# A change to a kernel

A Trainium2 kernel in Tile for eight cores. Each change is traced through the code before it is run; then its result is given, and at the end why.

## The inputs

From the reference program:

~~~python
D_MODEL = 1024
BATCH = 1
SEQ = 1024
DEPTH = 1
RET_HEADS = 4
RET_DK = 128
RET_DV = 256
RET_CHUNK = 128
GLA_HEADS = 4
GLA_DK = 128
GLA_DV = 256
GLA_RANK = 16
GLA_TAU = 16.0
GLA_LOG_GATE_MIN = -1.0
GLA_CHUNK = 64
SWA_Q_HEADS = 16
SWA_KV_HEADS = 4
SWA_HEAD_DIM = 64
SWA_WINDOW = 128
N_BRANCH = 3
BRANCH_WIDTH = RET_HEADS * RET_DV
D_FF = -(-8 * D_MODEL // (3 * 256)) * 256
NORM_EPS = 1e-6
GN_EPS = 1e-5
IN_SPLITS = (
    RET_HEADS * RET_DK, RET_HEADS * RET_DK, RET_HEADS * RET_DV, RET_HEADS * RET_DV,
    GLA_HEADS * GLA_DK, GLA_HEADS * GLA_DK, GLA_HEADS * GLA_DV, GLA_HEADS * GLA_DV, GLA_RANK,
    SWA_Q_HEADS * SWA_HEAD_DIM, SWA_KV_HEADS * SWA_HEAD_DIM, SWA_KV_HEADS * SWA_HEAD_DIM,
    N_BRANCH * D_MODEL,
)
D_IN = sum(IN_SPLITS)
kernel_name = "hybrid_retnet_gla_swa_gated_block"
_drawn_inputs = setup_float32
def setup_float32(seed: int = 0) -> dict:
    key = jax.random.key(0)
    ks = jax.random.split(key, 17)
    f32 = jnp.float32
    def nrm(k, shape, scale):
        return jax.random.normal(k, shape, f32) * scale
    def gain(k, n):
        return 1.0 + nrm(k, (DEPTH, n), 0.05)
    return {
        'x': nrm(ks[0], (BATCH, SEQ, D_MODEL), 1.0),
        'norm_mix_pre': gain(ks[1], D_MODEL),
        'norm_mix_post': gain(ks[2], D_MODEL),
        'w_in': nrm(ks[3], (DEPTH, D_MODEL, D_IN), D_MODEL ** -0.5),
        'ret_norm_w': gain(ks[4], RET_HEADS * RET_DV),
        'ret_norm_b': nrm(ks[5], (DEPTH, RET_HEADS * RET_DV), 0.02),
        'gla_w_alpha2': nrm(ks[6], (DEPTH, GLA_RANK, GLA_HEADS * GLA_DK), GLA_RANK ** -0.5),
        'gla_b_alpha': nrm(ks[7], (DEPTH, GLA_HEADS * GLA_DK), 0.1),
        'gla_norm_w': gain(ks[8], GLA_HEADS * GLA_DV),
        'attn_sinks': nrm(ks[9], (DEPTH, SWA_Q_HEADS), 0.5),
        'w_branch': nrm(ks[10], (DEPTH, N_BRANCH, BRANCH_WIDTH, D_MODEL), BRANCH_WIDTH ** -0.5),
        'w_out': nrm(ks[11], (DEPTH, D_MODEL, D_MODEL), D_MODEL ** -0.5),
        'norm_ffn_pre': gain(ks[12], D_MODEL),
        'norm_ffn_post': gain(ks[13], D_MODEL),
        'ffn_w_gate': nrm(ks[14], (DEPTH, D_MODEL, D_FF), D_MODEL ** -0.5),
        'ffn_w_up': nrm(ks[15], (DEPTH, D_MODEL, D_FF), D_MODEL ** -0.5),
        'ffn_w_down': nrm(ks[16], (DEPTH, D_FF, D_MODEL), D_FF ** -0.5),
    }
def setup_float32(seed=0):
    import zlib
    import numpy as np
    out = dict(_drawn_inputs(seed))
    spreads = {}
    factors = {'ret_norm_b': 4.897, 'attn_sinks': 3.247}
    for name, (base, spread) in spreads.items():
        noise = np.random.default_rng([zlib.crc32(name.encode()), seed]).standard_normal(out[name].shape)
        drawn = base * np.exp(spread * noise) if base else spread * noise
        out[name] = __import__('jax').numpy.asarray(drawn.astype(out[name].dtype))
    for name, factor in factors.items():
        out[name] = (out[name] * factor).astype(out[name].dtype)
    return out
def setup_inputs():
    return {k: jnp.asarray(v).astype(jnp.bfloat16) for k, v in setup_float32(0).items()}
~~~

## The kernel

This version passes the check below. Parts that the changes do not touch are left out, as marked.

~~~python
import math
import concourse.bass as bass
from concourse import mybir
from concourse.replica_groups import get_cc_xor_peer_info
F32 = mybir.dt.float32
BF16 = mybir.dt.bfloat16
I32 = mybir.dt.int32
U8 = mybir.dt.int8
ACT = mybir.ActivationFunctionType
ALU = mybir.AluOpType
AX = mybir.AxisListType
S = 1024
D = 1024
NT = 8
KD = 8
DFF = 2816
NF = DFF // 128
NEG = -1.0e30
GROUP = [list(range(8))]
C_GQ, C_GA, C_SQ, C_SK, C_GATE = 3072, 6144, 6160, 7184, 7696
KB = 1024
Z1 = 87 * KB
Z2 = 127 * KB
ZT = 177 * KB
TOP = 208 * KB - 160
OFF = {}
def _lay(start, items):
    for name, kb in items:
        OFF[name] = int(start)
        start += kb * KB
    return int(start)
_e = _lay(0, [("wbr0", 16), ("wbr2", 16), ("wbr1", 16), ("wout", 16), ("rcvg", 6), ("rcvs", 2),
              ("rcvl", 4), ("fin0", 1), ("fin1", 1), ("xoT", 2), ("wpost_e", 1), ("wpre2_e", 1), ("wpre2T", 0.03125), ("wpostT", 0.03125),
              ("scratch", 0.03125), ("wpost2", 1), ("fold", 0.5), ("ident", 0.25), ("ones", 0.25), ("mhalf", 0.03125),
              ("eps4", 0.03125), ("eps1", 0.03125), ("rq", 0.5), ("rb", 0.25)])
assert _e <= Z1
_lay(OFF["wout"], [("xo0", 1.25), ("xo1", 0.75), ("diag", 0.25)] + [(f"ho{i}", 0.5) for i in range(4)])
_lay(OFF["wbr1"], [("zm", 4), ("bcum", 4), ("junka", 2), ("junkv", 2)])
_e = _lay(Z1, [(f"hT{i}", 4) for i in range(4)] + [("wqk", 4), ("wvg", 8), ("wsq", 2), ("wskv", 2), ("wga", 0.5), ("wgt", 6), ("setup", 0.5)])
assert _e <= Z2
_e = _lay(Z2, [("vt", 4), ("ga_t", 4), ("gb_t", 4), ("sdec", 4), ("edec", 4), ("einv", 4),
               ("L", 8), ("P", 8), ("smask", 2), ("bias", 2), ("AT", 2), ("cmask", 0.5),
               ("sqT", 2), ("sv", 1), ("ob", 2), ("y", 2), ("qdT", 2), ("kiT", 2), ("skT", 2),
               ("msgg", 6), ("msgs", 2), ("lnw", 1.5), ("w_tmp", 1), ("dist", 1), ("dist_i", 1),
               ("ones_u", 1.5), ("w_eff", 1), ("b_eff", 0.5), ("th", 1), ("gs", 2)])
SMALL0, SMALL1 = _e, TOP
assert _e < TOP, _e
_lay(OFF["edec"], [("msgl", 4)])
_lay(OFF["AT"], [("wpre", 0.25)])
_lay(OFF["einv"], [("svT", 2)])
_lay(OFF["lnw"], [("st", 2)])
_lay(OFF["st"] + 2 * KB, [("PT", 4)])
assert OFF["PT"] + 4 * KB <= OFF["w_eff"]
_lay(OFF["smask"], [("kit", 2)])
_lay(OFF["y"], [("gaT", 2), ("alpha2", 0.25), ("ga_own", 0.25)])
_e = _lay(Z1, [(f"w{a}{i}", 8 if i < 5 else 4) for i in range(6) for a in "gu"])
assert _e <= ZT
_lay(OFF["wg0"], [("every0", 7), ("every1", 3.5), ("every2", 3.5)])
_lay(0, [(f"wd{i}", 8) for i in range(6)])
_e = _lay(ZT, [("mT", 2), ("ms", 4), ("mm2", 4), ("yw", 4), ("x1T", 2), ("x1f", 2), ("h2T", 2),
               ("hid", 5.5), ("sg", 2), ("n3", 0.03125), ("n3s", 0.0625)])
assert _e <= TOP, _e
_lay(OFF["yw"], [("ywT", 2), ("x1wT", 2)])
def input_shard_spec():
    head = ("core_b", "hbm")
    return {
        "x": (None, ("core_a", "core_b", "hbm"), None),
        "ret_norm_w": (None, head),
        "ret_norm_b": (None, head),
        "gla_norm_w": (None, head),
        "gla_w_alpha2": (None, None, head),
        "gla_b_alpha": (None, head),
        "attn_sinks": (None, ("core_a", "core_b", "hbm")),
    }
def kernel(tc, ins, outs):
    nc = tc.nc
    out = outs[0]
    pid_sp = nc.sync.partition_id()
    pid_dve = nc.vector.partition_id()
    x = ins["x"][0]
    w_in = ins["w_in"][0].rearrange("(k p) c -> p k c", p=128)
    with (
        tc.sbuf_pool(name="keep", bufs=1) as keep,
        tc.psum_pool(name="ps", bufs=1) as psp,
    ):
        small = [SMALL0]
        seen = {}
        def kt(shape, dt, name, bufs=1):
            free = math.prod(shape[1:]) * mybir.dt.size(dt)
            off = OFF.get(name, seen.get(name))
            if off is None:
                off = seen[name] = small[0]
                small[0] += -(-free // 32) * 32 * bufs
                assert small[0] <= SMALL1, (name, small[0])
            return keep.tile(shape, dt, name=name, tag=name, bufs=bufs, offset=off)
        def bank(shape, dt=F32, name="mm", tag="mm", bufs=8):
            return psp.tile(shape, dt, name=name, tag=tag, bufs=bufs)
        wbr = [None, None, None]
        ident = kt([128, 128], BF16, "ident")
        mhalf = kt([128, 8], F32, "mhalf")
        ones = kt([128, 128], BF16, "ones")
# ... lines 102 to 104 left out
        msgs = kt([128, 8, 128], BF16, "msgs")
        rcvg = kt([128, 24, 128], BF16, "rcvg")
        rcvs = kt([128, 8, 128], BF16, "rcvs")
        rcvl = kt([128, 8, 2, 128], BF16, "rcvl")
        xoT = kt([128, KD, 128], BF16, "xoT")
        wpostT = kt([128, KD], BF16, "wpostT")
        wpre2T = kt([128, KD], BF16, "wpre2T")
        wpost2 = kt([128, 512], BF16, "wpost2")
        fold = kt([128, 128], BF16, "fold")
        hT = [kt([128, NT, 2, 128], BF16, f"hT{i}") for i in range(4)]
        def h_tile(k, t):
            return hT[k // 2][:, t, k % 2, :]
        def h_half(k, half):
            return hT[k // 2][:, half * 4 : half * 4 + 4, k % 2, :]
        gaT = kt([32, NT, 128], BF16, "gaT")
        ET = mybir.EngineType
        with (
            tc.manual_schedule(engines={ET.PE, ET.Activation, ET.DVE, ET.Pool, ET.SP}),
            tc.collective(
                replica_groups=GROUP,
                shared_outs=[rcvg[:], rcvs[:], rcvl[:], gaT[:]] + [piece[:] for piece in hT],
                sems=8,
            ) as cc,
        ):
            xcut = ((0, 640), (640, D))
            xo = [kt([128, hi - lo], BF16, f"xo{h}") for h, (lo, hi) in enumerate(xcut)]
            for h, (lo, hi) in enumerate(xcut):
                nc.scalar.dma_start(out=xo[h][:], in_=x[:, lo:hi])
            def feature_tile(k):
                h = k * 128 // xcut[0][1]
                return xo[h][:, k * 128 - xcut[h][0] : (k + 1) * 128 - xcut[h][0]]
            wpre = kt([KD, 128], BF16, "wpre")
            nc.sync.dma_start(
                out=wpre[:], in_=ins["norm_mix_pre"][0].rearrange("(k p) -> k p", p=128)
            )
            wskv = kt([128, KD, 128], BF16, "wskv")
            wga = kt([128, KD, 32], BF16, "wga")
            nc.gpsimd.memset(wga[:], 0.0)
            kv_off = (pid_sp // 2) * 64
            for c in range(2):
                nc.sync.dma_start(
                    out=wskv[:, :, c * 64 : c * 64 + 64],
                    in_=w_in[:, :, bass.ds(C_SK + 256 * c + kv_off, 64)],
                )
            nc.sync.dma_start(out=wga[:, :, 0:16], in_=w_in[:, :, C_GA : C_GA + 16])
            wsq = kt([128, KD, 128], BF16, "wsq")
            nc.sync.dma_start(out=wsq[:], in_=w_in[:, :, bass.ds(C_SQ + pid_sp * 128, 128)])
            alpha2 = kt([32, 128], BF16, "alpha2")
            nc.gpsimd.memset(alpha2[:], 0.0)
            nc.sync.dma_start(out=alpha2[0:16, :], in_=ins["gla_w_alpha2"][0])
            balpha = kt([128, 1], BF16, "balpha")
            nc.sync.dma_start(out=balpha[:], in_=ins["gla_b_alpha"].rearrange("o p -> p o"))
            sink = kt([128, 2], BF16, "sink")
            nc.sync.dma_start(out=sink[:], in_=ins["attn_sinks"][0:1, :].to_broadcast([128, 2]))
            def after(ins, sent):
                tc.add_manual_dep(
                    ins.ins, sent.name,
                    mybir.DependencyInfo(
                        mybir.DependencyClass.Sync, mybir.DependencyReason.DATA
                    ),
                    reason="bulk loads behind the messages",
                )
            ones_f = kt([128, 128], BF16, "setup")
            nc.gpsimd.memset(ones_f[:], 1.0)
            nc.gpsimd.memset(mhalf[:], -0.5)
            nc.gpsimd.affine_select(
                out=ident[:], in_=ones_f[:], pattern=[[-1, 128]],
                compare_op=ALU.is_equal, fill=0.0, base=0, channel_multiplier=1,
            )
            scratch = kt([128, 1], F32, "scratch")
            nc.scalar.activation(scratch[:], ident[:, 0:1], ACT.Sqrt)
            smask = kt([128, NT, 128], BF16, "smask")
            nc.vector.memset(smask[:], 1.0)
            nc.vector.memset(smask[:, :, 0:1], 0.0)
            sv = kt([128, NT, 64], BF16, "sv")
            tab = kt([128, 7, 8], F32, "tab")
            nc.gpsimd.memset(tab[:], 0.0)
# ... lines 182 to 197 left out
            )
            warm = bank([128, 512])
            for _ in range(4):
                nc.tensor.matmul(warm[:], lhsT=ident[:], rhs=smask[:, 0:4, :], start=True, stop=True)
            wpre_f = kt([128, KD], F32, "wpre_f")
            wps = bank([128, KD], BF16)
            nc.tensor.transpose(wps[:], wpre[:], ident[0:KD, 0:KD])
            diag = kt([128, 128], BF16, "diag")
            nc.vector.reciprocal(rx[:, 4:5], rx[:, 3:4])
            nc.vector.tensor_scalar_mul(diag[:], ident[:], rx[:, 4:5])
            nc.scalar.copy(wpre_f[:], wps[:])
            incx, hos = [], []
            for i in range(4):
                ho = kt([128, 2, 128], BF16, f"ho{i}")
                for j in range(2):
                    k = 2 * i + j
                    tp = bank([128, 128])
                    nc.tensor.matmul(
                        tp[:], lhsT=feature_tile(k), rhs=diag[:], start=True, stop=True
                    )
                    if j == 0:
                        nc.vector.tensor_scalar_mul(ho[:, j, :], tp[:], wpre_f[:, k : k + 1])
                    else:
                        nc.scalar.activation(
                            ho[:, j, :], tp[:], ACT.Copy, scale=wpre_f[:, k : k + 1]
                        )
                hos.append(ho)
            def send_h(i):
                incx.append(
                    cc.remote_dma_broadcast_einops(
                        hT[i][:], hos[i][:], remote_sem=cc.sems[3 + i],
                        repeat="R p k t -> S p R k t",
                    )
                )
            send_h(0)
            send_h(1)
            gps = bank([32, 128])
            for k in range(KD):
                nc.tensor.matmul(
                    gps[:], lhsT=wga[:, k, :], rhs=hos[k // 2][:, k % 2, :],
                    start=(k == 0), stop=(k == KD - 1),
                )
            ga_own = kt([32, 128], BF16, "ga_own")
            nc.vector.tensor_copy(ga_own[:], gps[:])
            inca = cc.remote_dma_broadcast_einops(
                gaT[:], ga_own[:], remote_sem=cc.sems[7], repeat="R p t -> S p R t"
            )
            send_h(2)
            sent = nc.cur_bb.bb.instructions[-1]
            send_h(3)
            cc.wait_inc(cc.sems[7], inca, acquire=[gaT[:]])
            for i in range(4):
                cc.wait_inc(cc.sems[3 + i], incx[i], acquire=[hT[i][:]])
            base_v = (pid_sp // 4) * 3072 + 1024 + (pid_sp % 4) * 256
            wvg = kt([128, KD, 2, 256], BF16, "wvg")
            for a in range(2):
                ld = nc.sync.dma_start(
                    out=wvg[:, :, a, :], in_=w_in[:, :, bass.ds(base_v + 1024 * a, 256)]
                )
                if a == 0:
                    after(ld, sent)
            lnw = kt([128, 3, 256], BF16, "lnw")
            for i, nm in enumerate(("ret_norm_w", "ret_norm_b", "gla_norm_w")):
                nc.sync.dma_start(out=lnw[:, i, :], in_=ins[nm][0:1, :].to_broadcast([128, 256]))
            base_sp = (pid_sp // 4) * 3072 + (pid_sp % 4) * 128
            wqk = kt([128, KD, 2, 128], BF16, "wqk")
            for a in (1, 0):
                nc.sync.dma_start(
                    out=wqk[:, :, a, :], in_=w_in[:, :, bass.ds(base_sp + 512 * a, 128)]
                )
            wgt = kt([128, KD, 3, 128], BF16, "wgt")
            nc.sync.dma_start(
                out=wgt[:].rearrange("p k n c -> p k (n c)"),
                in_=w_in[:, :, bass.ds(C_GATE + pid_sp * 384, 384)],
            )
            def proj(lhs_of_k, half, m=128):
                ps = bank([m, 512])
                for k in range(KD):
                    nc.tensor.matmul(
                        ps[:].rearrange("p (a c) -> p a c", a=4), lhsT=lhs_of_k(k),
                        rhs=h_half(k, half), start=(k == 0), stop=(k == KD - 1),
                    )
                return slice(half * 512, (half + 1) * 512), ps
            for h in range(2):
                tp = bank([128, 4, 128], BF16)
                for j in range(4):
                    nc.tensor.transpose(tp[:, j, :], feature_tile(h * 4 + j), ident[:])
                nc.scalar.copy(xoT[:, h * 4 : h * 4 + 4, :], tp[:])
            nc.scalar.activation(scratch[:], ident[:, 0:1], ACT.Exp)
            nc.gpsimd.memset(ones[:], 1.0 / D)
            for c in range(2):
                fc = fold[:, c * 64 : c * 64 + 64]
                nc.gpsimd.tensor_add(fc, ident[:, 0:64], ident[:, 64:128])
                nc.gpsimd.tensor_scalar_mul(fc, fc, 1.0 / D)
            nc.gpsimd.memset(eps4[:], 4e-6)
# ... lines 293 to 300 left out
            nc.vector.tensor_copy(
                cst[:], tab[:, :, bass.ds(pid_dve, 1)].rearrange("p a o -> p (a o)")
            )
            sel_ret, sel_gla, zcap, eps_h = (cst[:, i : i + 1] for i in range(4))
# ... lines 305 to 308 left out
            nc.gpsimd.tensor_scalar_mul(nsel_ret[:], sel_ret, -1.0)
            hsel = kt([128, 2], F32, "hsel")
            nc.gpsimd.tensor_scalar_mul(hsel[:], cst[:, 0:2], 0.5)
            dist_i = kt([128, 256], I32, "dist_i")
            nc.gpsimd.iota(dist_i[:], pattern=[[-1, 256]], base=128, channel_multiplier=1)
            dist = kt([128, 256], F32, "dist")
            nc.gpsimd.tensor_copy(dist[:], dist_i[:])
            bias = kt([128, 2, 256], F32, "bias")
            for a in range(2):
                nc.gpsimd.tensor_scalar_mul(bias[:, a, :], dist[:], cst[:, 4 + a : 5 + a])
            nc.gpsimd.affine_select(
                out=bias[:], in_=bias[:], pattern=[[0, 2], [-1, 256]],
                compare_op=ALU.is_ge, fill=NEG, base=128, channel_multiplier=1,
            )
            nc.gpsimd.affine_select(
                out=bias[:], in_=bias[:], pattern=[[0, 2], [1, 256]],
                compare_op=ALU.is_ge, fill=NEG, base=-1, channel_multiplier=-1,
            )
            sink_f = kt([128, 2], F32, "sink_f")
            nc.gpsimd.tensor_copy(sink_f[:], sink[:])
            w_eff = kt([128, 256], BF16, "w_eff")
            b_eff = kt([128, 256], BF16, "b_eff")
            w_tmp = kt([128, 256], F32, "w_tmp")
            nc.gpsimd.tensor_scalar_mul(w_tmp[:], lnw[:, 0, :], hsel[:, 0:1])
            nc.gpsimd.tensor_scalar_mul(b_eff[:], lnw[:, 1, :], hsel[:, 0:1])
            cmask = kt([128, 4, 128], U8, "cmask")
            ones_u = kt([128, 4, 128], U8, "ones_u")
            nc.gpsimd.memset(ones_u[:], 1)
            nc.gpsimd.affine_select(
                out=cmask[:], in_=ones_u[:], pattern=[[0, 4], [1, 128]],
                compare_op=ALU.is_ge, fill=0.0, base=0, channel_multiplier=-1,
            )
            AT = kt([128, NT, 128], BF16, "AT")
            nc.gpsimd.memset(AT[:], 0.0)
            kps = [bank([128, 4, 128]) for _ in range(2)]
            qps = [bank([128, 4, 128]) for _ in range(2)]
            skT = kt([128, S], BF16, "skT")
            svT = kt([128, S], BF16, "svT")
            zm = kt([128, S], F32, "zm")
            def log_decay():
                for half in range(2):
                    ps = bank([128, 512])
                    sl = slice(half * 512, (half + 1) * 512)
                    nc.tensor.matmul(
                        ps[:], lhsT=alpha2[:],
                        rhs=gaT[:, half * 4 : half * 4 + 4, :].rearrange("p a c -> p (a c)"),
                        start=True, stop=True,
                    )
                    nc.vector.tensor_scalar(zm[:, sl], ps[:], zoff[:], -16.0, ALU.add, ALU.max)
                nc.scalar.activation(zm[:], zm[:], ACT.Exp, scale=-1.0)
                nc.scalar.activation(zm[:], zm[:], ACT.Ln, bias=1.0)
            for i in range(4):
                ks = (2 * i, 2 * i + 1)
                for pss, w in ((kps, wskv), (qps, wsq)):
                    for half in range(2):
                        for k in ks:
                            nc.tensor.matmul(
                                pss[half][:], lhsT=w[:, k, :], rhs=h_half(k, half),
                                start=(k == 0), stop=(k == KD - 1),
                            )
                    if i == 3 and w is wskv:
                        for half in range(2):
                            sl = slice(half * 512, (half + 1) * 512)
                            ps = kps[half][:].rearrange("p a c -> p (a c)")
                            nc.vector.tensor_copy(skT[0:64, sl], ps[0:64, :])
                            nc.scalar.copy(skT[64:128, sl], ps[0:64, :])
                        nc.vector.tensor_copy(
                            svT[64:128, 0:512], kps[0][64:128, :, :].rearrange("p a c -> p (a c)")
                        )
                if i == 0:
                    log_decay()
            def load_branch(n):
                wbr[n] = kt([128, KD, D], BF16, f"wbr{n}")
                nc.sync.dma_start(
                    out=wbr[n][:], in_=ins["w_branch"][0, n].rearrange("(k p) d -> p k d", p=128)
                )
            load_branch(2)
            load_branch(0)
            sqT = kt([128, S], BF16, "sqT")
            for half in range(2):
                sl = slice(half * 512, (half + 1) * 512)
                ps = qps[half][:].rearrange("p a c -> p (a c)")
                nc.scalar.mul(sqT[:, sl], ps, 0.125)
            nc.scalar.copy(svT[64:128, 512:S], kps[1][64:128, :, :].rearrange("p a c -> p (a c)"))
            vt = kt([128, NT, 256], BF16, "vt")
            ga_t = kt([128, NT, 256], BF16, "ga_t")
            gb_t = kt([128, NT, 256], BF16, "gb_t")
            def vg_proj(t):
                ps = bank([128, 2, 256])
                for k in range(KD):
                    nc.tensor.matmul(
                        ps[:].rearrange("p a c -> p (a c)"),
                        lhsT=h_tile(k, t),
                        rhs=wvg[:, k, :, :].rearrange("p a c -> p (a c)"),
                        start=(k == 0), stop=(k == KD - 1),
                    )
                return ps
            def vg_out(t, ps):
                nc.scalar.copy(vt[:, t, :], ps[:, 0, :])
                th = kt([128, 256], BF16, "th", bufs=2)
                nc.scalar.activation(th[:], ps[:, 1, :], ACT.Tanh, scale=0.5)
                gs = kt([128, 256], BF16, "gs", bufs=4)
                nc.vector.scalar_tensor_tensor(
                    out=gs[:], in0=th[:], scalar=1.0, in1=ps[:, 1, :],
                    op0=ALU.add, op1=ALU.mult,
                )
                nc.gpsimd.tensor_mul(ga_t[:, t, :], gs[:], w_eff[:])
                nc.gpsimd.tensor_mul(gb_t[:, t, :], gs[:], b_eff[:])
            class Window:
                def __init__(self, g):
                    self.g = g
                def scores(self):
                    g = self.g
                    self.L = kt([128, 8, 256], F32, "L")
                    self.P = kt([128, 8, 256], BF16, "P", bufs=2)
                    self.mx, self.nm, self.sm, self.es = (
                        kt([128, 8], F32, f"sw_{v}", bufs=2) for v in ("mx", "nm", "sm", "es")
                    )
                    for j2 in range(2):
                        pair = [bank([128, 2, 256]) for _ in range(2)]
                        k0s = [0 if g * 4 + j2 * 2 + jj > 0 else 128 for jj in range(2)]
                        for jj, k0 in enumerate(k0s):
                            n = g * 4 + j2 * 2 + jj
                            for a in range(2):
                                hs = slice(a * 64, a * 64 + 64)
                                nc.tensor.matmul(
                                    pair[a][:, jj, k0:], lhsT=sqT[hs, n * 128 : (n + 1) * 128],
                                    rhs=skT[hs, (n - 1) * 128 + k0 : (n + 1) * 128],
                                    start=True, stop=True,
                                )
                        for jj, k0 in enumerate(k0s):
                            for a in range(2):
                                i = 2 * (j2 * 2 + jj) + a
                                nc.vector.tensor_tensor_reduce(
                                    out=self.L[:, i, k0:], in0=pair[a][:, jj, k0:],
                                    in1=bias[:, a, k0:], scale=1.0, scalar=sink_f[:, a : a + 1],
                                    op0=ALU.add, op1=ALU.max, accum_out=self.mx[:, i : i + 1],
                                )
                        h4 = slice(j2 * 4, j2 * 4 + 4)
                        nc.vector.tensor_scalar_mul(self.nm[:, h4], self.mx[:, h4], -1.0)
                    nc.vector.tensor_sub(
                        self.es[:].rearrange("p (j a) -> p j a", a=2),
                        sink_f[:].unsqueeze(1).to_broadcast([128, 4, 2]),
                        self.mx[:].rearrange("p (j a) -> p j a", a=2),
                    )
                def exps(self, lo, hi):
                    for i in range(lo, hi):
                        k0 = 0 if self.g * 4 + i // 2 > 0 else 128
                        nc.scalar.activation(
                            self.P[:, i, k0:], self.L[:, i, k0:], ACT.Exp,
                            bias=self.nm[:, i : i + 1], accum_out=self.sm[:, i : i + 1],
                        )
                    if hi == 8:
                        nc.scalar.activation(self.es[:], self.es[:], ACT.Exp)
                def flip(self):
                    g = self.g
                    self.PT = kt([128, 8, 2, 128], BF16, "PT")
                    for j2 in range(2):
                        pt = bank([128, 4, 2, 128], BF16)
                        for i2 in range(4):
                            i = j2 * 4 + i2
                            for kb in range(2):
                                if g * 4 + i // 2 > 0 or kb == 1:
                                    nc.tensor.transpose(
                                        pt[:, i2, kb, :], self.P[:, i, kb * 128 : (kb + 1) * 128],
                                        ident[:],
                                    )
                        if g == 0 and j2 == 0:
                            nc.scalar.copy(self.PT[:, 0:2, 1, :], pt[:, 0:2, 1, :])
                            nc.scalar.copy(self.PT[:, 2:4, :, :], pt[:, 2:4, :, :])
                        else:
                            nc.scalar.copy(self.PT[:, j2 * 4 : j2 * 4 + 4, :, :], pt[:])
                def values(self):
                    g = self.g
                    po = bank([128, 8, 64])
                    for i in range(8):
                        n = g * 4 + i // 2
                        for kb in range(0 if n > 0 else 1, 2):
                            nc.tensor.matmul(
                                po[:, i, :], lhsT=self.PT[:, i, kb, :], rhs=sv[:, n - 1 + kb, :],
                                start=(kb == 0 or n == 0), stop=(kb == 1),
                            )
# ... lines 491 to 493 left out
                    nc.vector.tensor_mul(
                        self.ob[:], po[:], self.sm[:].unsqueeze(2).to_broadcast([128, 8, 64])
                    )
                def emit(self):
                    pt = bank([128, 4, 128], BF16)
                    for j in range(4):
                        nc.tensor.transpose(
                            pt[:, j, :],
                            self.ob[:, 2 * j : 2 * j + 2, :].rearrange("p a d -> p (a d)"), ident[:],
                        )
                    nc.scalar.copy(msgs[:, self.g * 4 : (self.g + 1) * 4, :], pt[:])
            nc.vector.tensor_scalar(zm[:], zm[:], -1.0 / 16.0, zcap, ALU.mult, ALU.min)
            bcum = kt([128, NT, 128], F32, "bcum")
            bflat = bcum[:].rearrange("p n c -> p (n c)")
            nc.vector.tensor_tensor_scan(
                out=bflat, data0=smask[:].rearrange("p n c -> p (n c)"),
                data1=zm[:], initial=0.0, op0=ALU.mult, op1=ALU.add,
            )
            w0, w1 = Window(0), Window(1)
            v0 = vg_proj(0)
            w0.scores()
            nc.vector.scalar_tensor_tensor(
                out=w_eff[:], in0=lnw[:, 2, :], scalar=hsel[:, 1:2], in1=w_tmp[:],
                op0=ALU.mult, op1=ALU.add,
            )
            svp = bank([128, NT, 64], BF16)
            for t in range(NT):
                nc.tensor.transpose(
                    svp[:, t, :], svT[64:128, t * 128 : (t + 1) * 128], ident[64:128, 64:128]
                )
            nc.vector.tensor_copy(sv[:], svp[:])
            vg_out(0, v0)
            w0.exps(0, 4)
            v1 = vg_proj(1)
            vg_out(1, v1)
            w0.exps(4, 8)
            mid = kt([128, NT], F32, "mid")
            nc.vector.tensor_copy(mid[:], bcum[:, :, 63])
            nc.vector.tensor_sub(
                bcum[:], bcum[:], mid[:].unsqueeze(2).to_broadcast([128, NT, 128])
            )
            fs = kt([128, NT], F32, "fs")
            nc.vector.tensor_add(fs[:, 0:7], bcum[:, 0:7, 127], mid[:, 1:8])
            v2 = vg_proj(2)
            vg_out(2, v2)
            edec = kt([128, S], F32, "edec")
            einv = kt([128, S], F32, "einv")
            v3 = vg_proj(3)
            vg_out(3, v3)
            v4 = vg_proj(4)
            vg_out(4, v4)
            w0.flip()
            nc.scalar.activation(einv[:], bflat, ACT.Exp, scale=-1.0)
            nc.scalar.activation(edec[:], bflat, ACT.Exp)
            nc.scalar.activation(fs[:, 0:7], fs[:, 0:7], ACT.Exp)
            w1.scores()
            kiT = kt([128, S], BF16, "kiT")
            qdT = kt([128, S], BF16, "qdT")
            def k_proj(half):
                sl, ps = proj(lambda k: wqk[:, k, 1, :], half)
                nc.vector.tensor_mul(kiT[:, sl], ps[:], einv[:, sl])
            def q_proj(half):
                sl, ps = proj(lambda k: wqk[:, k, 0, :], half)
                nc.vector.scalar_tensor_tensor(
                    out=qdT[:, sl], in0=ps[:], scalar=128.0 ** -0.5, in1=edec[:, sl],
                    op0=ALU.mult, op1=ALU.mult,
                )
# ... lines 561 to 567 left out
            w0.emit()
            kit = kt([128, NT, 128], BF16, "kit")
            sdec = kt([128, NT, 256], BF16, "sdec")
            msgl = kt([128, 8, 2, 128], BF16, "msgl")
            st6 = kt([128, NT, 6], F32, "st6")
            mv = kt([128, NT, 2], F32, "mv")
            rs = kt([128, NT], F32, "rs")
            nmr = kt([128, NT], F32, "nmr")
            lin = {"st": None}
            def flip_k():
                pst = bank([128, NT, 128], BF16)
                for c in range(NT):
                    nc.tensor.transpose(pst[:, c, :], kiT[:, c * 128 : (c + 1) * 128], ident[:])
                nc.vector.tensor_copy(kit[:], pst[:])
            def intra(g):
                ps = bank([128, 4, 128])
                for j in range(4):
                    sl = slice((g * 4 + j) * 128, (g * 4 + j + 1) * 128)
                    nc.tensor.matmul(
                        ps[:, j, :], lhsT=kiT[:, sl], rhs=qdT[:, sl], start=True, stop=True
                    )
                nc.vector.copy_predicated(AT[:, g * 4 : (g + 1) * 4, :], cmask[:], ps[:])
            def state(c):
                ps = bank([128, 256])
                nc.tensor.matmul(ps[:], lhsT=kit[:, c, :], rhs=vt[:, c, :], start=True, stop=True)
                st = kt([128, 256], F32, "st", bufs=2)
                if c == 0:
# ... lines 595 to 649 left out
            def head_gate(g):
                for j in range(2):
                    c, y = 2 * g + j, lin["y", g][j]
                    nc.vector.tensor_mul(y[:], y[:], ga_t[:, c, :])
                for j in range(2):
                    c, y = 2 * g + j, lin["y", g][j]
                    nc.vector.tensor_add(y[:], y[:], gb_t[:, c, :])
            def head_flip(g):
                tp = bank([128, 2, 2, 128], BF16)
                for j in range(2):
                    for b in range(2):
                        nc.tensor.transpose(
                            tp[:, j, b, :], lin["y", g][j][:, b * 128 : (b + 1) * 128], ident[:]
                        )
                nc.scalar.copy(msgl[:, 2 * g : 2 * g + 2, :, :], tp[:])
            def gates(n, half):
                _, ps = proj(lambda k: wgt[:, k, n, :], half)
                nc.scalar.activation(
                    msgg[:, half * 4 : (half + 1) * 4, n, :],
                    ps[:].rearrange("p (a c) -> p a c", a=4), ACT.Tanh, scale=0.5,
                )
            FG = [(0, 4), (4, 4), (8, 4), (12, 4), (16, 4), (20, 2)]
# ... lines 672 to 675 left out
            def load_ffn(i):
                f0, nf = FG[i]
                for d, v_, a in ((wg, vg, "g"), (wu, vu, "u")):
                    d[i] = kt([128, KD, nf * 128], BF16, f"w{a}{i}")
                    yield nc.sync.dma_start(out=d[i][:], in_=v_[:, :, f0 * 128 : (f0 + nf) * 128])
            def load_down(i):
                f0, nf = FG[i]
                wd[i] = kt([128, nf, D], BF16, f"wd{i}")
                return nc.sync.dma_start(out=wd[i][:], in_=vd[:, f0 : f0 + nf, :])
# ... lines 685 to 752 left out
            after(late[0], sent)
            cc.wait_inc(cc.sems[1], incs, acquire=[rcvs[:]])
            cc.wait_inc(cc.sems[2], incl, acquire=[rcvl[:]])
            cc.wait_inc(cc.sems[0], incg, acquire=[rcvg[:]])
        with tc.manual_schedule(engines={ET.PE, ET.Activation, ET.DVE, ET.Pool}):
            one = ident[:, 0:1]
            scratch = kt([128, 1], F32, "scratch")
            tc.keep_in_program_order(nc.scalar.activation(scratch[:], one, ACT.Sqrt))
            HT = 64
# ... lines 762 to 773 left out
            def branch(n, ps, dbs, sl):
                for j, db in enumerate(range(dbs.start, dbs.stop)):
                    for k in range(KD):
                        rhs = rcvs[:, k, sl] if n == 2 else rcvl[:, n * 4 + k // 2, k % 2, sl]
                        nc.tensor.matmul(
                            ps[:, j, :], lhsT=wbr[n][:, k, db * 128 : (db + 1) * 128], rhs=rhs,
                            start=(k == 0), stop=(k == KD - 1),
                        )
            def gated(n, ps, dbs, sl, dst):
                nc.vector.scalar_tensor_tensor(
                    out=dst, in0=rcvg[:, n * 8 + dbs.start : n * 8 + dbs.stop, sl], scalar=1.0,
                    in1=ps, op0=ALU.add, op1=ALU.mult,
                )
# ... lines 787 to 791 left out
                def gate():
                    gated(n, ps[:], dbs, row.sl, mm2[:])
                def add():
                    if n == 0:
                        nc.gpsimd.tensor_add(ms[at], ms[at], mm2[:])
                    else:
                        nc.vector.tensor_add(mT[at], ms[at], mm2[:])
                return gate, add
            class Row:
                def __init__(self, a):
                    self.a, self.sl = a, halves[a]
                def w_out(self):
                    self.y = bank([128, KD, HT])
                    for ks in (range(0, 4), range(4, KD)):
                        for db in range(KD):
                            for k in ks:
                                nc.tensor.matmul(
                                    self.y[:, db, :], lhsT=wout[:, k, db * 128 : (db + 1) * 128],
                                    rhs=mT[:, k, self.sl], start=(k == 0 and db == 0),
                                    stop=(k == KD - 1 and db == KD - 1),
                                )
                def square(self, src):
                    self.sq = kt([128, KD, HT], BF16, "sg", bufs=2)
                    nc.scalar.activation(self.sq[:], src, ACT.Square)
                def mean(self, eps):
                    ps = bank([128, HT])
                    for k in range(KD):
                        nc.tensor.matmul(
                            ps[:], lhsT=ones[:], rhs=self.sq[:, k, :],
                            start=(k == 0), stop=(k == KD - 1),
                        )
                    self.q = kt([128, HT], F32, "rq", bufs=2)
                    nc.scalar.activation(self.q[:], ps[:], ACT.Sqrt, bias=eps[:])
                def rstd(self):
                    self.r = kt([128, HT], BF16, "rb", bufs=2)
                    with nc.allow_low_precision(reason="scales a bf16 row"):
                        nc.vector.reciprocal(self.r[:], self.q[:])
                def normed(self, out, x, n):
                    nc.vector.tensor_mul(
                        out, x, self.r[:].unsqueeze(1).to_broadcast([128, n, HT])
                    )
                def weigh(self):
                    self.square(self.y[:])
                    self.yw = kt([128, KD, HT], BF16, "ywT", bufs=2)
                    nc.vector.tensor_mul(self.yw[:], self.y[:], wpost_e[:])
                def residual(self):
                    x1 = x1T[:, :, self.sl]
                    self.rstd()
                    self.normed(self.yw[:], self.yw[:], KD)
                    nc.vector.tensor_add(x1, self.yw[:], xoT[:, :, self.sl])
                    self.square(x1)
                def weigh2(self):
                    self.x1w = kt([128, KD, HT], BF16, "x1wT", bufs=2)
                    nc.vector.tensor_mul(self.x1w[:], x1T[:, :, self.sl], wpre2_e[:])
                def finish(self):
                    self.rstd()
                    for ks in (lo4, hi4):
                        self.normed(h2T[:, ks, self.sl], self.x1w[:, ks, :], 4)
# ... lines 850 to 879 left out
            class Group:
                def __init__(self, i, sl=slice(0, 128)):
                    self.i, self.sl, self.n = i, sl, sl.stop - sl.start
                    self.p = {}
# ... lines 884 to 897 left out
                def act(self):
                    f0, nf = FG[self.i]
                    sg = kt([128, 4, self.n], BF16, "sg", bufs=2)
                    nc.scalar.activation(sg[:, 0:nf, :], self.p[0][:, 0:nf, :], ACT.Silu)
                    nc.vector.tensor_mul(
                        hid[:, f0 : f0 + nf, self.sl], sg[:, 0:nf, :], self.p[1][:, 0:nf, :]
                    )
# ... lines 905 to 931 left out
                def __init__(self, row):
                    self.sl = row.sl
                    self.ps = [bank([128, hi - lo]) for lo, hi in cuts]
                    self.r = kt([128, 2], F32, "n3", bufs=2)
                    self.s = kt([128, 2], BF16, "n3s", bufs=2)
                def residual(self):
                    tp = bank([128, 4, 128], BF16)
                    for k in range(KD):
                        c = k // 4 * 64
                        nc.tensor.transpose(tp[c : c + 64, k % 4, :], x1T[:, k, self.sl], ident[:])
                    self.x1 = kt([128, 512], BF16, "x1f", bufs=2)
                    nc.scalar.copy(self.x1[:], tp[:].rearrange("p j c -> p (j c)"))
                def mm(self, fr, u):
                    lo, hi = cuts[u]
                    for f in fr:
                        for c in range(2):
                            nc.tensor.matmul(
                                self.ps[u][c * 64 : c * 64 + 64, :], lhsT=hid[:, f, self.sl],
                                rhs=wd[f // 4][:, f % 4, c * 512 + lo : c * 512 + hi],
                                start=(f == 0), stop=(f == NF - 1),
                            )
                def square(self):
                    self.yw = kt([128, 512], F32, "yw", bufs=2)
                    for u, (lo, hi) in enumerate(cuts):
                        jk = kt([128, hi - lo], BF16, "sg", bufs=2)
                        with nc.allow_low_precision(reason="partial sums enter a bf16 product"):
                            nc.scalar.activation(
                                jk[:], self.ps[u][:], ACT.Square, accum_out=self.s[:, u : u + 1]
                            )
                        nc.vector.tensor_mul(
                            self.yw[:, lo:hi], self.ps[u][:], wpost2[:, lo:hi]
                        )
                def rstd(self):
                    ms_ = bank([128, 1])
                    for u in range(2):
                        nc.tensor.matmul(
                            ms_[:], lhsT=fold[:], rhs=self.s[:, u : u + 1],
                            start=(u == 0), stop=(u == 1),
                        )
                    nc.scalar.activation(self.r[:, 0:1], ms_[:], ACT.Sqrt, bias=eps1[:])
                    nc.vector.reciprocal(self.r[:, 1:2], self.r[:, 0:1])
                def out(self, tile):
                    for u in range(2):
                        us = slice(u * 256, u * 256 + 256)
                        nc.vector.scalar_tensor_tensor(
                            out=tile[:, us], in0=self.yw[:, us], scalar=self.r[:, 1:2],
                            in1=self.x1[:, us], op0=ALU.mult, op1=ALU.add,
                        )
# ... lines 980 to 1005 left out
        ) as cc:
            for arm in tc.SwitchCoreId([ET.Pool]):
                rank = arm.logical % 8
                if rank == 0:
                    cc.wait_entry_barrier(synchronizes=[])
                    for h in range(len(sends)):
                        cc.wait_inc(cc.sems[h], 80, acquire=[every[h][:]])
                else:
                    peer = get_cc_xor_peer_info(arm.logical, rank, node_id_4=arm.node_id_4)
# ... lines 1015 to 1030 left out
~~~

## The check

Each version is built for the chip and then run in the instruction-level simulator with its race detector on. The run must end, and the outputs must be finite and agree with the reference within bounds. A version can fail by a data race, a semaphore race, a deadlock, NaN or inf, wrong values, a read of memory that it has not written, or a refusal by the build. The simulator fills memory that was never written with NaN and refuses most reads of bytes that still belong to an earlier tile. Tile gives a tile its slot at its first write; tiles of one tag take their slots in the order in which the code first writes them, while other ready work may be reordered; a deadlock over slots is found when the kernel is built.

## Change 1, to the kernel above

~~~diff
--- before.py
+++ after.py
@@ -47,7 +47,9 @@
 assert _e < TOP, _e
 _lay(OFF["edec"], [("msgl", 4)])
 _lay(OFF["AT"], [("wpre", 0.25)])
-_lay(OFF["einv"], [("svT", 2)])
+_lay(OFF["einv"], [("svT", 1), ("xkv", 1)])
+_lay(OFF["sdec"], [("kv_all", 8)])
+assert OFF["edec"] == OFF["sdec"] + 4 * KB
 _lay(OFF["lnw"], [("st", 2)])
 _lay(OFF["st"] + 2 * KB, [("PT", 4)])
 assert OFF["PT"] + 4 * KB <= OFF["w_eff"]
@@ -77,6 +79,7 @@
     out = outs[0]
     pid_sp = nc.sync.partition_id()
     pid_dve = nc.vector.partition_id()
+    pid_act = nc.scalar.partition_id()
     x = ins["x"][0]
     w_in = ins["w_in"][0].rearrange("(k p) c -> p k c", p=128)
     with (
@@ -117,13 +120,14 @@
         def h_half(k, half):
             return hT[k // 2][:, half * 4 : half * 4 + 4, k % 2, :]
         gaT = kt([32, NT, 128], BF16, "gaT")
+        kv_all = kt([128, 8, 512], BF16, "kv_all")
         ET = mybir.EngineType
         with (
             tc.manual_schedule(engines={ET.PE, ET.Activation, ET.DVE, ET.Pool, ET.SP}),
             tc.collective(
                 replica_groups=GROUP,
-                shared_outs=[rcvg[:], rcvs[:], rcvl[:], gaT[:]] + [piece[:] for piece in hT],
-                sems=8,
+                shared_outs=[rcvg[:], rcvs[:], rcvl[:], gaT[:], kv_all[:]] + [piece[:] for piece in hT],
+                sems=9,
             ) as cc,
         ):
             xcut = ((0, 640), (640, D))
@@ -137,15 +141,11 @@
             nc.sync.dma_start(
                 out=wpre[:], in_=ins["norm_mix_pre"][0].rearrange("(k p) -> k p", p=128)
             )
-            wskv = kt([128, KD, 128], BF16, "wskv")
+            wskv = kt([128, KD, 64], BF16, "wskv")
             wga = kt([128, KD, 32], BF16, "wga")
             nc.gpsimd.memset(wga[:], 0.0)
-            kv_off = (pid_sp // 2) * 64
-            for c in range(2):
-                nc.sync.dma_start(
-                    out=wskv[:, :, c * 64 : c * 64 + 64],
-                    in_=w_in[:, :, bass.ds(C_SK + 256 * c + kv_off, 64)],
-                )
+            kv_off = C_SK + (pid_sp % 2) * 256 + (pid_sp // 2) * 64
+            nc.sync.dma_start(out=wskv[:], in_=w_in[:, :, bass.ds(kv_off, 64)])
             nc.sync.dma_start(out=wga[:, :, 0:16], in_=w_in[:, :, C_GA : C_GA + 16])
             wsq = kt([128, KD, 128], BF16, "wsq")
             nc.sync.dma_start(out=wsq[:], in_=w_in[:, :, bass.ds(C_SQ + pid_sp * 128, 128)])
@@ -256,20 +256,6 @@
                 )
                 if a == 0:
                     after(ld, sent)
-            lnw = kt([128, 3, 256], BF16, "lnw")
-            for i, nm in enumerate(("ret_norm_w", "ret_norm_b", "gla_norm_w")):
-                nc.sync.dma_start(out=lnw[:, i, :], in_=ins[nm][0:1, :].to_broadcast([128, 256]))
-            base_sp = (pid_sp // 4) * 3072 + (pid_sp % 4) * 128
-            wqk = kt([128, KD, 2, 128], BF16, "wqk")
-            for a in (1, 0):
-                nc.sync.dma_start(
-                    out=wqk[:, :, a, :], in_=w_in[:, :, bass.ds(base_sp + 512 * a, 128)]
-                )
-            wgt = kt([128, KD, 3, 128], BF16, "wgt")
-            nc.sync.dma_start(
-                out=wgt[:].rearrange("p k n c -> p k (n c)"),
-                in_=w_in[:, :, bass.ds(C_GATE + pid_sp * 384, 384)],
-            )
             def proj(lhs_of_k, half, m=128):
                 ps = bank([m, 512])
                 for k in range(KD):
@@ -326,6 +312,65 @@
             )
             sink_f = kt([128, 2], F32, "sink_f")
             nc.gpsimd.tensor_copy(sink_f[:], sink[:])
+            kps = bank([128, 4, 128])
+            qps = [bank([128, 4, 128]) for _ in range(2)]
+            skT = kt([128, S], BF16, "skT")
+            svT = kt([128, 512], BF16, "svT")
+            zm = kt([128, S], F32, "zm")
+            def log_decay():
+                for half in range(2):
+                    ps = bank([128, 512])
+                    sl = slice(half * 512, (half + 1) * 512)
+                    nc.tensor.matmul(
+                        ps[:], lhsT=alpha2[:],
+                        rhs=gaT[:, half * 4 : half * 4 + 4, :].rearrange("p a c -> p (a c)"),
+                        start=True, stop=True,
+                    )
+                    nc.vector.tensor_scalar(zm[:, sl], ps[:], zoff[:], -16.0, ALU.add, ALU.max)
+                nc.scalar.activation(zm[:], zm[:], ACT.Exp, scale=-1.0)
+                nc.scalar.activation(zm[:], zm[:], ACT.Ln, bias=1.0)
+            for i in range(4):
+                ks = (2 * i, 2 * i + 1)
+                for k in ks:
+                    for half in range(2):
+                        nc.tensor.matmul(
+                            kps[half * 64 : half * 64 + 64, :, :], lhsT=wskv[:, k, :],
+                            rhs=h_half(k, half), start=(k == 0), stop=(k == KD - 1),
+                        )
+                if i == 3:
+                    xkv = kt([128, 512], BF16, "xkv")
+                    nc.vector.tensor_copy(xkv[:], kps[:].rearrange("p a c -> p (a c)"))
+                    inckv = cc.remote_dma_broadcast_einops(
+                        kv_all[:], xkv[:], remote_sem=cc.sems[8], repeat="R p t -> S p R t"
+                    )
+                    kv_sent = nc.cur_bb.bb.instructions[-1]
+                    cc.wait_inc(cc.sems[8], inckv, acquire=[kv_all[:]])
+                for half in range(2):
+                    for k in ks:
+                        nc.tensor.matmul(
+                            qps[half][:], lhsT=wsq[:, k, :], rhs=h_half(k, half),
+                            start=(k == 0), stop=(k == KD - 1),
+                        )
+                if i == 0:
+                    log_decay()
+            lnw = kt([128, 3, 256], BF16, "lnw")
+            for i, nm in enumerate(("ret_norm_w", "ret_norm_b", "gla_norm_w")):
+                ld = nc.sync.dma_start(
+                    out=lnw[:, i, :], in_=ins[nm][0:1, :].to_broadcast([128, 256])
+                )
+                if i == 0:
+                    after(ld, kv_sent)
+            base_sp = (pid_sp // 4) * 3072 + (pid_sp % 4) * 128
+            wqk = kt([128, KD, 2, 128], BF16, "wqk")
+            for a in (1, 0):
+                nc.sync.dma_start(
+                    out=wqk[:, :, a, :], in_=w_in[:, :, bass.ds(base_sp + 512 * a, 128)]
+                )
+            wgt = kt([128, KD, 3, 128], BF16, "wgt")
+            nc.sync.dma_start(
+                out=wgt[:].rearrange("p k n c -> p k (n c)"),
+                in_=w_in[:, :, bass.ds(C_GATE + pid_sp * 384, 384)],
+            )
             w_eff = kt([128, 256], BF16, "w_eff")
             b_eff = kt([128, 256], BF16, "b_eff")
             w_tmp = kt([128, 256], F32, "w_tmp")
@@ -340,43 +385,6 @@
             )
             AT = kt([128, NT, 128], BF16, "AT")
             nc.gpsimd.memset(AT[:], 0.0)
-            kps = [bank([128, 4, 128]) for _ in range(2)]
-            qps = [bank([128, 4, 128]) for _ in range(2)]
-            skT = kt([128, S], BF16, "skT")
-            svT = kt([128, S], BF16, "svT")
-            zm = kt([128, S], F32, "zm")
-            def log_decay():
-                for half in range(2):
-                    ps = bank([128, 512])
-                    sl = slice(half * 512, (half + 1) * 512)
-                    nc.tensor.matmul(
-                        ps[:], lhsT=alpha2[:],
-                        rhs=gaT[:, half * 4 : half * 4 + 4, :].rearrange("p a c -> p (a c)"),
-                        start=True, stop=True,
-                    )
-                    nc.vector.tensor_scalar(zm[:, sl], ps[:], zoff[:], -16.0, ALU.add, ALU.max)
-                nc.scalar.activation(zm[:], zm[:], ACT.Exp, scale=-1.0)
-                nc.scalar.activation(zm[:], zm[:], ACT.Ln, bias=1.0)
-            for i in range(4):
-                ks = (2 * i, 2 * i + 1)
-                for pss, w in ((kps, wskv), (qps, wsq)):
-                    for half in range(2):
-                        for k in ks:
-                            nc.tensor.matmul(
-                                pss[half][:], lhsT=w[:, k, :], rhs=h_half(k, half),
-                                start=(k == 0), stop=(k == KD - 1),
-                            )
-                    if i == 3 and w is wskv:
-                        for half in range(2):
-                            sl = slice(half * 512, (half + 1) * 512)
-                            ps = kps[half][:].rearrange("p a c -> p (a c)")
-                            nc.vector.tensor_copy(skT[0:64, sl], ps[0:64, :])
-                            nc.scalar.copy(skT[64:128, sl], ps[0:64, :])
-                        nc.vector.tensor_copy(
-                            svT[64:128, 0:512], kps[0][64:128, :, :].rearrange("p a c -> p (a c)")
-                        )
-                if i == 0:
-                    log_decay()
             def load_branch(n):
                 wbr[n] = kt([128, KD, D], BF16, f"wbr{n}")
                 nc.sync.dma_start(
@@ -389,7 +397,6 @@
                 sl = slice(half * 512, (half + 1) * 512)
                 ps = qps[half][:].rearrange("p a c -> p (a c)")
                 nc.scalar.mul(sqT[:, sl], ps, 0.125)
-            nc.scalar.copy(svT[64:128, 512:S], kps[1][64:128, :, :].rearrange("p a c -> p (a c)"))
             vt = kt([128, NT, 256], BF16, "vt")
             ga_t = kt([128, NT, 256], BF16, "ga_t")
             gb_t = kt([128, NT, 256], BF16, "gb_t")
@@ -509,8 +516,20 @@
                 out=bflat, data0=smask[:].rearrange("p n c -> p (n c)"),
                 data1=zm[:], initial=0.0, op0=ALU.mult, op1=ALU.add,
             )
+            for half in range(2):
+                sl, hs = slice(half * 512, (half + 1) * 512), slice(half * 64, half * 64 + 64)
+                for eng, pid, a in ((nc.vector, pid_dve, 0), (nc.scalar, pid_act, 1)):
+                    copy = eng.tensor_copy if a == 0 else eng.copy
+                    copy(
+                        skT[a * 64 : a * 64 + 64, sl],
+                        kv_all[hs, bass.ds(pid // 2 * 2, 1), :].rearrange("p o t -> p (o t)"),
+                    )
+            nc.vector.tensor_copy(
+                svT[:], kv_all[:, bass.ds(pid_dve // 2 * 2 + 1, 1), :].rearrange("p o t -> p (o t)")
+            )
             w0, w1 = Window(0), Window(1)
             v0 = vg_proj(0)
+            v1 = vg_proj(1)
             w0.scores()
             nc.vector.scalar_tensor_tensor(
                 out=w_eff[:], in0=lnw[:, 2, :], scalar=hsel[:, 1:2], in1=w_tmp[:],
@@ -518,13 +537,11 @@
             )
             svp = bank([128, NT, 64], BF16)
             for t in range(NT):
-                nc.tensor.transpose(
-                    svp[:, t, :], svT[64:128, t * 128 : (t + 1) * 128], ident[64:128, 64:128]
-                )
+                hs, c = slice(t // 4 * 64, t // 4 * 64 + 64), t % 4 * 128
+                nc.tensor.transpose(svp[:, t, :], svT[hs, c : c + 128], ident[hs, hs])
             nc.vector.tensor_copy(sv[:], svp[:])
             vg_out(0, v0)
             w0.exps(0, 4)
-            v1 = vg_proj(1)
             vg_out(1, v1)
             w0.exps(4, 8)
             mid = kt([128, NT], F32, "mid")
~~~

### Trace

1. The hunks in order:
   - Layout: `svT` shrinks to 1 KiB, `xkv` takes the next 1 KiB of `einv`, and `kv_all` (8 KiB) covers `sdec` and `edec`.
   - `pid_act` is added.
   - `kv_all` joins `shared_outs`; `sems` goes from 8 to 9.
   - `wskv` becomes 64 columns, loaded once at a rank-dependent column.
   - The `lnw`, `wqk`, `wgt` loads move down, the first behind `kv_sent`.
   - `kps` becomes one bank whose two partition halves hold the two token halves; `xkv` is copied, broadcast and waited on through `sems[8]`.
   - The old projection block and the old `svT` copies go.
   - `skT` and `svT` are filled from `kv_all` with per-core indices.
   - `v1 = vg_proj(1)` moves ahead of `w0.scores()`.
   - The `svp` transposes take rows 0:64 for t<4 and 64:128 for t>=4.

2. Layout. From Z2 the items are `vt` 0-4 KiB, `ga_t` 4-8, `gb_t` 8-12, `sdec` 12-16, `edec` 16-20, `einv` 20-24. `kv_all` is [128, 8, 512] bf16, so 8*512*2 = 8192 bytes, exactly 12-20; the assertion `OFF["edec"] == OFF["sdec"] + 4 * KB` holds. `svT` and `xkv` are 512*2 = 1024 bytes each, inside `einv`. `wskv` is 8*64*2 = 1 KiB in a 2 KiB place. The later owners `edec`, `sdec`, `msgl` and `einv` are first written after the printed uses of `kv_all`, `xkv` and `svT`, with tile dependencies in between. Space is no obstacle.

3. Does each rank get the right columns? `kv_off = C_SK + (pid_sp % 2) * 256 + (pid_sp // 2) * 64`. Rank 0 loads 7184 (K head 0), rank 1 loads 7440 (V head 0), rank 5 loads 7184+256+128 = 7568 (V head 2), rank 7 loads 7632 (V head 3). The reader takes slot `pid // 2 * 2` for K and that plus one for V: rank 5 reads slots 4 and 5, K and V of head 2. Its query heads 10 and 11 need kv head 2. The mapping agrees.

4. `kps` has two accumulation groups in one bank. For k=0, half 0 writes partitions 0-63 with `start`, then half 1 writes 64-127 with `start`; k=1 adds to both; k=7 stops both. Can the second `start` wipe the first group? The Trainium skill's PSUM page says that the clear covers the bank times only the quadrants written, and that groups in different quadrants are independent. Here they are quadrants 0-1 and 2-3. Both contract all 128 rows, so they differ by column tile only, which that page allows in one bank. Output 64x512 fp32 is one bank. Closed.

5. The semaphore. `sems[0]` to `sems[7]` were taken; `sems[8]` is incremented only by the `xkv` broadcast, and waited on once by `cc.wait_inc(cc.sems[8], inckv, acquire=[kv_all[:]])`. No other increment can meet that wait.

6. Is there a cycle through `after(ld, kv_sent)`? The send needs `xkv`, hence `kps`, hence `wskv` and `hT`; their loads and sends precede it. The first `lnw` load waits for the send. The printed first users of `lnw` are `w_tmp` and `b_eff` on Pool, which now come after the send in code order. `wqk` and `wgt` are used later still. The chain runs one way.

7. The copies from `kv_all`. Half 0 reads rows 0-63, half 1 rows 64-127, each into `skT` columns 0-511 or 512-1023 at partitions 0 and 64. Each is a one-input SBUF copy, on DVE with `pid_dve` and on ACT with `pid_act`, so each index comes from its own engine. All of `skT` is written. `svT` gets rows 0-63 for tokens 0-511 and rows 64-127 for tokens 512-1023, all 128 rows.

8. PSUM slots with `v1` earlier. In first-write order: `kps`, two `qps`, two `log_decay` banks, `v0`, `v1`, four score banks, `svp`: 12 tiles over 8 slots. `v0` and `v1` are held through the scores; four score banks and `svp` make seven live at most. The earlier `kps`, `qps` and `log_decay` banks are released by readers that do not depend on the scores. No slot deadlock appears.

9. The `svp` transposes. `svp = bank([128, NT, 64], BF16)` takes 8*64*2 = 1024 bytes, all in one bank. The trips:
   - t=0: `svT[0:64, 0:128]`, `ident[0:64, 0:64]`, into `svp[:, 0, :]`.
   - t=3: rows 0:64, columns 384:512, into `svp[:, 3, :]`.
   - t=4: rows 64:128, columns 0:128, `ident[64:128, 64:128]`, into `svp[:, 4, :]`.
   - t=7: rows 64:128, columns 384:512, into `svp[:, 7, :]`.

   Token order is right: t=4 is token 512, held in the upper rows. The values would be correct one at a time.

10. Does the change of rows between t=3 and t=4 matter? The operands contract 64 rows, starting at partition 0 and then at partition 64, so the row tile changes from 0 to 64. All eight write output partitions 0-127, so t=3 and t=4 share every quadrant of the one bank. They are adjacent on the PE queue. The Trainium skill's PSUM page states that different row tiles cannot access the same PSUM bank at the same time, and that software must synchronise them; two such TensorE writes of one tiling mode into one bank and quadrant raise the collision error at four or more fp32 columns.

11. Does something separate them? PE queue order exists, but the Trainium skill's TensorE page says that work on differing row groups runs concurrently, with starts about 4 ns apart, so issue order does not keep the two writes apart. Both are in one engine's stream with no reader between t=3 and t=4, and the scheduler adds only queue order between these two TensorE instructions. Disjoint columns (512-byte offset) do not help, since the collision is by bank and quadrant.

12. Comparison with the rest of the kernel: `scores` has row tiles 0 and 64 (`hs = slice(a * 64, ...)`) and writes them into separate banks, `pair[a]`. The removed transposes read only rows 64:128, so they kept one row tile for `svp`. The new loop is the only printed place found where two row tiles meet unsynchronised in one bank.

13. Weighing. Column choice, semaphore 8, load order, space and slot use all close. What remains is the pair t=3 and t=4 in the single `svp` bank, present on every core because the PE program order places them side by side. It would be met before any numerical comparison. The lines left out (among them `state` and part of `values`) do not stand between the two transposes. The forecast is a PSUM bank conflict between the row tiles.

Verdict before the run: it fails with a data race (chance of passing: 14 in 100).

### Result

The version failed with a data race.

~~~text
concourse.bass_interp.WorkerRaceCondition: Worker process crashed during simulation: 1 (exit code 1), 4 (exit code 1), 6 (exit code 1)
Worker 1 raised bass_rust.PsumBankConflict: PSUM bank conflict (core 0): PE WRITE(mm_440) and the earlier PE WRITE(mm_440) both use PSUM bank 3, partitions 0-31, and nothing orders them: the earlier instruction is PE instruction #182 and engine PE is only synchronized with PE instructions through #126. PSUM collision: two Tensor Engine matmuls from different row tiles (stationary operands at SBUF partitions 0 and 64, tiling mode 64x128) write the same PSUM bank quadrant (partitions 0-127 and 0-127) without ordering. The PE array runs different row tiles of one tiling mode concurrently; on trn2 [cut]
Prior Instruction I-444 :  PE Matmult out=[dt.bfloat16@mm_440_set+192:[[512, 128], [1, 64]]] in=[dt.bfloat16@ident_106_set:[[128, 64], [1, 64]], dt.bfloat16@svT_308_set+384:[[512, 64], [1, 128]]] start_tensor_calc=True stop_tensor_calc=True is_transpose=True tile_size=(64, 128) tile_position=(0, 0) ldweights=False  layer=timed_kernel
Current Instruction I-445 :  PE Matmult out=[dt.bfloat16@mm_440_set+256:[[512, 128], [1, 64]]] in=[dt.bfloat16@ident_106_set+8256:[[128, 64], [1, 64]], dt.bfloat16@svT_308_set+32768:[[512, 64], [1, 128]]] start_tensor_calc=True stop_tensor_calc=True is_transpose=True tile_size=(64, 128) tile_position=(64, 0) ldweights=False  layer=timed_kernel
Prior Instruction Traceback:
File "kernel.py", line 541, in kernel
nc.tensor.transpose(svp[:, t, :], svT[hs, c : c + 128], ident[hs, hs])
Current Instruction Traceback:
File "kernel.py", line 541, in kernel
nc.tens
~~~

## Trying a fix

Steps 9 to 11 found this: I-444 is t=3 (element offset 192, row tile 0) and I-445 is t=4 (offset 256, row tile 64), both writing `mm_440`, bank 3. Each row tile needs its own bank, as `pair[a]` has; the cut message adds nothing needed.

~~~diff
--- before.py
+++ after.py
@@ -536,9 +536,10 @@
                 op0=ALU.mult, op1=ALU.add,
             )
-            svp = bank([128, NT, 64], BF16)
+            svp = [bank([128, 4, 64], BF16) for _ in range(2)]
             for t in range(NT):
                 hs, c = slice(t // 4 * 64, t // 4 * 64 + 64), t % 4 * 128
-                nc.tensor.transpose(svp[:, t, :], svT[hs, c : c + 128], ident[hs, hs])
-            nc.vector.tensor_copy(sv[:], svp[:])
+                nc.tensor.transpose(svp[t // 4][:, t % 4, :], svT[hs, c : c + 128], ident[hs, hs])
+            for half in range(2):
+                nc.vector.tensor_copy(sv[:, half * 4 : half * 4 + 4, :], svp[half][:])
             vg_out(0, v0)
             w0.exps(0, 4)
~~~

Trips 0 to 3 now write one bank from row tile 0, trips 4 to 7 another from row tile 64, and two copies fill all eight token blocks of `sv`. The new cost is one PSUM slot: `v0`, `v1`, four score banks and two `svp` banks make eight of eight, with the score banks freed by earlier DVE reads. The main remaining risk is a fault behind the first one, in the `kv_all` exchange or in left-out lines. Chance of passing: 82 in 100.

The patched version passed the check.

The run confirms that no check objects once each row tile writes a bank of its own, and that the slots suffice for the second `svp` bank; the patched version was not run on a chip. The patch cures the fault and adds no wait between the two row tiles. It gives up one more PSUM slot and splits the copy into `sv` in two. The printed code shows no other place where two row tiles write one bank with nothing ordering them.

## Why change 1 failed

The rule that decides the case is the one that step 10 cites: different row tiles of one tiling mode may not write one bank and quadrant at the same time, software must order such writes, and PE queue order does not do so. Before the change, every `svp` transpose contracted rows 64:128, so the bank had one row tile.

The hazard is not the simulator's alone: the PSUM page cited there reports a measured error 1004 for such row-tile writes at four or more fp32 columns, and each transpose covers 32 words. These transposes themselves were not run on a chip.

The trace in hindsight. The forecast was right, and by the true cause. Steps 9 to 11 decided it, and they hold. One number is loose as stated for the pair: step 11's "512-byte offset" is where t=4 starts; t=3 starts at 384 bytes, so the two writes start 128 bytes apart. The columns are disjoint either way. Step 5 is loose in wording: `cc.wait_inc` itself holds no engine, and it is the later DVE and ACT copies reading `kv_all` that wait for the count; its conclusion stands. The patched version keeps the rank mapping, the `kps` halves, the ninth semaphore and the moved loads, so the simulator accepts those. It also holds one bank more than the seven that step 8 counted, and the build found no deadlock.

To carry over. When a change makes transposes or matmuls contract fewer than 128 rows at differing start partitions, check that different row tiles of one tiling mode do not write the same PSUM bank and quadrant without a wait or an explicit drain that orders them; disjoint columns and queue order are not enough.
